# A change to a kernel

A Trainium2 kernel in raw Bass. Each change is traced through the code before it is run; then its result is given, and at the end why.

## The inputs

From the reference program:

~~~python
D_MODEL = 1024
BATCH = 1
SEQ = 256
DEPTH = 1
D_MIX = D_MODEL
CONV_WIDTH = D_MIX // 2
CONV_GROUPS = 8
CONV_K = 3
GLA_WIDTH = D_MIX - CONV_WIDTH
GLA_HEADS = 4
GLA_DV = GLA_WIDTH // GLA_HEADS
GLA_DK = GLA_DV // 2
GLA_RANK = 16
GLA_NORMALIZER = 16.0
GLA_CHUNK = 64
N_EXPERTS = 32
TOP_K = 4
D_FF = D_MODEL
SWIGLU_LIMIT = 7.0
SWIGLU_ALPHA = 1.702
MOE_BLOCK = 256
RMS_EPS = 1e-5
D_IN = 3 * CONV_WIDTH + 2 * GLA_HEADS * GLA_DK + 2 * GLA_WIDTH + GLA_RANK
kernel_name = "hybrid_conv_gla_moe_block"
_drawn_inputs = setup_inputs
def setup_inputs(seed: int = 0) -> dict:
    key = jax.random.key(seed)
    ks = jax.random.split(key, 17)
    f32 = jnp.float32
    def nrm(k, shape, scale):
        return jax.random.normal(k, shape, f32) * scale
    return {
        "x": nrm(ks[0], (BATCH, SEQ, D_MODEL), 1.0),
        "norm_mix_g": 1.0 + nrm(ks[1], (DEPTH, D_MODEL), 0.02),
        "w_in": nrm(ks[2], (DEPTH, D_MODEL, D_IN), D_MODEL ** -0.5),
        "conv_w": nrm(ks[3], (DEPTH, CONV_K, CONV_WIDTH), CONV_K ** -0.5),
        "w_gk_up": nrm(ks[4], (DEPTH, GLA_RANK, GLA_HEADS * GLA_DK), GLA_RANK ** -0.5),
        "b_gk_up": nrm(ks[5], (DEPTH, GLA_HEADS * GLA_DK), 0.1),
        "gla_norm_g": 1.0 + nrm(ks[6], (DEPTH, GLA_DV), 0.02),
        "w_out": nrm(ks[7], (DEPTH, D_MIX, D_MODEL), D_MIX ** -0.5),
        "norm_ffn_g": 1.0 + nrm(ks[8], (DEPTH, D_MODEL), 0.02),
        "w_router": nrm(ks[9], (DEPTH, D_MODEL, N_EXPERTS), D_MODEL ** -0.5),
        "b_router": nrm(ks[10], (DEPTH, N_EXPERTS), 0.01),
        "w_gate_up": nrm(ks[11], (DEPTH, N_EXPERTS, D_MODEL, 2 * D_FF), D_MODEL ** -0.5),
        "b_gate_up": nrm(ks[12], (DEPTH, N_EXPERTS, 2 * D_FF), 0.02),
        "w_down": nrm(ks[13], (DEPTH, N_EXPERTS, D_FF, D_MODEL), D_FF ** -0.5),
        "b_down": nrm(ks[14], (DEPTH, N_EXPERTS, D_MODEL), 0.02),
        "norm_final_g": 1.0 + nrm(ks[15], (D_MODEL,), 0.02),
    }
def setup_inputs(seed=0):
    import zlib
    import numpy as np
    out = dict(_drawn_inputs(seed))
    spreads = {}
    factors = {'gla_norm_g': 3.248,
     'b_router': 2.917,
     'b_gate_up': 6.225,
     'b_down': 7.204,
     'norm_final_g': 2.868}
    for name, (base, spread) in spreads.items():
        noise = np.random.default_rng([zlib.crc32(name.encode()), seed]).standard_normal(out[name].shape)
        drawn = base * np.exp(spread * noise) if base else spread * noise
        out[name] = jnp.asarray(drawn.astype(out[name].dtype))
    for name, factor in factors.items():
        out[name] = (out[name] * factor).astype(out[name].dtype)
    return out
~~~

## The kernel

This version passes the check below. Parts that the changes do not touch are left out, as marked.

~~~python
import numpy as np
import concourse.bass as bass
from concourse import mybir
from contextlib import ExitStack
P = 128
D = 1024
T = 256
TT = T // P
KT = D // P
CONV = 512
CT = CONV // P
TAPS = 3
HEADS = 4
DK = 64
DV = 128
PAIRS = HEADS // 2
CH = 64
# ... lines 18 to 20 left out
E = 32
TOP = 4
F = 1024
# ... lines 24 to 26 left out
SLOTS = 64
# ... lines 28 to 31 left out
assert SPLITS == 4
NCOLS = 2 + 1 + TAPS * CT + KT
FFN0 = 2 + 1 + TAPS * CT
CHUNK = 4096
RING = 6
# ... lines 37 to 50 stand in the diff
          w_router, b_router, w_gate_up, b_gate_up, w_down, b_down, norm_final_g, out):
    f32 = mybir.dt.float32
# ... lines 53 to 57 left out
    ds = bass.ds
    x_v = x[0].rearrange("(t p) d -> p t d", p=P)
    out_v = out[0].rearrange("(t p) d -> p t d", p=P)
# ... lines 61 to 67 stand in the diff
    ctx = ExitStack()
    with ctx:
        def sb(name, shape, dt=f32, scope=ctx):
            return scope.enter_context(nc.sbuf_tensor(name, shape, dt))
        def sem(name):
            return ctx.enter_context(nc.semaphore(name))
        ring = sb("ring", [P, RING, CHUNK])
        xs = sb("x_sb", [P, TT, D])
        g_bc = sb("g_bc", [P, D])
# ... lines 77 to 83 stand in the diff
        ss = sb("ss", [P, TT])
        var = sb("var", [P, TT])
# ... lines 86 to 89 left out
        rank1 = sb("rank1", [P, TT, E])
        bias_t = sb("bias_t", [P, 2, F // P, E])
# ... lines 92 to 102 stand in the diff
        gffn_bc = rb("gffn_bc", [P, D])
        wr = rb("wr", [P, KT, E])
        wr_g = rb("wr_g", [P, KT, E])
# ... lines 106 to 126 left out
        def mb(name, shape, dt=f32):
# ... lines 128 to 150 left out
        sil = mb("sil", [P, HEADS, T])
        state = mb("state", [P, NCH - 1, PAIRS, 2, DV])
        sc = mb("sc", [P, TT, HEADS, P])
        reset = mb("reset", [P, PAIRS * NCH, CH])
        u_t = mb("u_t", [P, CT, T])
# ... lines 156 to 181 stand in the diff
        start.close()
        y_out = sb("y_out", [P, TT, D])
        bank = [ctx.enter_context(nc.psum_tensor(f"bank{i}", [P, 512], f32)) for i in range(8)]
        y_ps = [[bank[4 + 2 * t + n] for n in range(2)] for t in range(TT)]
# ... lines 186 to 191 left out
        s_slot = [sem(f"slot{i}_loaded") for i in range(RING)]
        s_used = sem("chunk_used")
# ... lines 194 to 200 left out
        s_rr = sem("rsqrt_refined")
# ... lines 202 to 232 left out
        s_h2 = sem("h2_ready")
        s_bt = sem("bias_transposed")
        s_btk = sem("bias_t_ready")
        s_lg = sem("logits_ready")
# ... lines 237 to 247 left out
        s_table = sem("table_ready")
        s_be = sem("bias_picked")
# ... lines 250 to 277 stand in the diff
        s_out = sem("out_stored")
        s_dve = sem("dve_step")
# ... lines 280 to 285 left out
        def chunk_view(c, k):
            return ring[:, slot_of(c), :].rearrange("p (k n) -> p k n", k=k)
# ... lines 288 to 294 stand in the diff
            for t in range(TT):
                sp.dma_start(xs[:, t, :], x_v[:, t, :]).then_inc(s_x[t], 16)
            sp.dma_start(rows[0:2, :], b_gk_up[0].rearrange("(a p) -> a p", p=P)).then_inc(s_small, 16)
            sp.dma_start(rows[2:3, :], gla_norm_g).then_inc(s_small, 16)
# ... lines 299 to 301 left out
            sp.dma_start(rows[FFN0:NCOLS, :], norm_ffn_g[0].rearrange("(a p) -> a p", p=P)).then_inc(s_small, 16)
            sp.dma_start(wgu[:, :, :], w_gk_up[0].rearrange("r (a p) -> r a p", p=P)).then_inc(s_small, 16)
            for c in range(MIX_CHUNKS):
                if c >= RING:
                    sp.wait_ge(s_used, c - RING + 1)
                if c < WO:
                    src = win_v[:, :, col0[c]:col0[c] + 512]
                else:
                    src = wout_v[:, :, (c - WO) * 512:(c - WO + 1) * 512]
                sp.dma_start(chunk_view(c, KT), src).then_inc(s_slot[slot_of(c)], 16)
            def load_item(it, e):
# ... lines 313 to 325 stand in the diff
            n = sp.value_load(n_items[0:1, 0:1], min_val=E, max_val=E + EXTRA)
            with sp.If(n > E):
                with sp.Fori(E, n) as it:
                    sp.wait_ge(s_table, 1)
                    e = sp.value_load(table[0:1, ds(it, 1)], min_val=0, max_val=E - 1)
                    load_item(it, e)
            for t in range(TT):
                sp.wait_ge(s_fin, t + 1)
                sp.dma_start(out_v[:, t, :], y_out[:, t, :]).then_inc(s_out, 16)
            sp.wait_ge(s_out, 16 * TT)
        @block.gpsimd
        def _(pool):
            steps = [0]
            def link(ins):
                steps[0] += 1
                ins.then_inc(s_pool, 1)
                pool.wait_ge(s_pool, steps[0])
            link(pool.memset(ident[:, :], 0.0))
            link(pool.affine_select(out=ident[:, :], in_=ident[:, :], compare_op=ALU.not_equal, fill=1.0,
                                    base=0, pattern=[[-1, P]], channel_multiplier=1))
# ... lines 346 to 352 left out
            link(pool.memset(reset[:, :, :], 1.0))
            pool.affine_select(out=reset[:, :, :], in_=reset[:, :, :], compare_op=ALU.is_gt, fill=0.0,
# ... lines 355 to 364 stand in the diff
                           channel_multiplier=0, allow_small_or_imprecise_dtypes=True))
            link(pool.iota(boff_c[:, :], pattern=[[P, BLOCKS - 1]], base=P,
                           channel_multiplier=0, allow_small_or_imprecise_dtypes=True))
            link(pool.iota(exp_c[:, :], pattern=[[0, 1]], base=0,
                           channel_multiplier=1, allow_small_or_imprecise_dtypes=True))
            link(pool.iota(extra1[:, :], pattern=[[1, EXTRA]], base=1,
                           channel_multiplier=0, allow_small_or_imprecise_dtypes=True))
            link(pool.memset(table_f[:, :], 0.0))
            pool.iota(table_f[:, 0:E], pattern=[[1, E]], base=0,
                      channel_multiplier=0, allow_small_or_imprecise_dtypes=True).then_inc(s_const, 1)
            for t in range(TT):
                pool.wait_ge(s_sck, 2 * (t + 1))
                pool.affine_select(out=sc[:, t, :, :], in_=sc[:, t, :, :], compare_op=ALU.is_ge, fill=0.0,
                                   base=0, pattern=[[0, HEADS], [1, P]], channel_multiplier=-1).then_inc(s_mask, 1)
        @block.scalar
        def _(act_e):
# ... lines 381 to 386 left out
            def rsqrt(norm, t):
# ... lines 388 to 391 left out
                act_e.activation(rstd[:, t:t + 1], lnv[:, t:t + 1], ACT.Exp, scale=-0.5).then_inc(s_rs, 1)
# ... lines 393 to 408 left out
            def keep(n):
                what, i = PROJ[n]
                src = bank[n % 4]
# ... lines 412 to 421 left out
                act_e.copy(o, src_ap).then_inc(s_pk, 1)
# ... lines 423 to 427 left out
            act_e.activation(lb[:, :, :], la[:, :, :], ACT.Exp, scale=-1.0).then_inc(s_sp, 1)
# ... lines 429 to 432 left out
            act_e.activation(e_pos[:, :, :], lb[:, :, :], ACT.Exp, scale=1.0 / NORMALIZER).then_inc(s_ex, 1)
            act_e.activation(e_neg[:, :, :], lb[:, :, :], ACT.Exp, scale=-1.0 / NORMALIZER).then_inc(s_ex, 1)
            act_e.activation(e_rem[:, :, :], gk[:, :, :], ACT.Exp, scale=1.0 / NORMALIZER).then_inc(s_ex, 1)
# ... lines 436 to 438 left out
            act_e.activation(sil[:, :, :], g_t[:, :, :], ACT.Exp, scale=-1.0).then_inc(s_sg, 1)
# ... lines 440 to 445 left out
            for i in range(2):
                act_e.wait_ge(s_ms, i + 1)
                o = o_r[:, 2 * i:2 * i + 2, :]
                act_e.activation(o, bank[5 + i][:, :].rearrange("p (a t) -> p a t", a=2), ACT.Ln,
                                 scale=1.0 / DV, bias=eps_c[:, 0:1]).then_inc(s_ol, 1)
                act_e.wait_ge(s_ol, i + 1)
                act_e.activation(o, o, ACT.Exp, scale=-0.5).then_inc(s_or, 1)
            act_e.wait_ge(s_yconv, 2)
            act_e.wait_ge(s_wr, 1)
            act_e.dma_start(bgu[:, :], b_gate_up[0]).then_inc(s_bias, 16)
            for i in range(SPLITS):
                act_e.dma_start(bdn[i * E:(i + 1) * E, :], b_down[0]).then_inc(s_bias, 16)
            for t in range(TT):
# ... lines 459 to 470 left out
                if t == 0:
                    act_e.wait_ge(s_bias, 16 * (1 + SPLITS))
                    act_e.copy(bdn_sp[:, :], bdn[:, :]).then_inc(s_bh, 1)
# ... lines 474 to 477 left out
            act_e.preload_act_table_set("sigmoid_and_others")
            act_e.wait_ge(s_bt, 1)
# ... lines 480 to 556 stand in the diff
                square_sum(t, y_out[:, t, :])
                rsqrt(2, t)
        @block.vector
        def _(dve):
            steps = [0]
            def link(ins):
                steps[0] += 1
                ins.then_inc(s_dve, 1)
                dve.wait_ge(s_dve, steps[0])
            def rstd_of(norm, t):
# ... lines 567 to 569 left out
                dve.tensor_scalar(var[:, c], ss[:, c], 1.0 / D, EPS, ALU.mult, ALU.add).then_inc(s_var, 1)
                dve.wait_ge(s_rs, n + 1)
                dve.tensor_tensor(tmp2[:, c], rstd[:, c], rstd[:, c], ALU.mult).then_inc(s_rr, 1)
                dve.wait_ge(s_rr, 4 * n + 1)
                dve.tensor_tensor(tmp2[:, c], tmp2[:, c], var[:, c], ALU.mult).then_inc(s_rr, 1)
                dve.wait_ge(s_rr, 4 * n + 2)
                dve.tensor_scalar(tmp2[:, c], tmp2[:, c], -0.5, 1.5, ALU.mult, ALU.add).then_inc(s_rr, 1)
                dve.wait_ge(s_rr, 4 * n + 3)
                dve.tensor_tensor(rstd[:, c], rstd[:, c], tmp2[:, c], ALU.mult).then_inc(s_rr, 1)
                dve.wait_ge(s_rr, 4 * n + 4)
            dve.wait_ge(s_small_t, 1)
            dve.tensor_copy(gmix_c[:, :], bank[4][:, 0:KT]).then_inc(s_cols, 1)
            for t in range(TT):
                rstd_of(0, t)
                dve.tensor_scalar(h_row[:, t, :], xs[:, t, :], rstd[:, t:t + 1], None, ALU.mult).then_inc(s_h, 1)
# ... lines 585 to 609 left out
            dve.tensor_tensor(gk_c, lb_c[:, :, CH - 1:CH].broadcast_to([P, PAIRS * NCH, CH]), lb_c,
                              ALU.subtract).then_inc(s_cs, 1)
            dve.wait_ge(s_pk, 2)
            dve.wait_ge(s_ex, 1)
            dve.scalar_tensor_tensor(out=q_dec[:, :, :], in0=qk[:, 0, :, :], scalar=DK ** -0.5, in1=e_pos[:, :, :],
                                     op0=ALU.mult, op1=ALU.mult).then_inc(s_dec, 1)
            dve.wait_ge(s_ex, 2)
            for a in range(2):
                r = slice(DK * a, DK * (a + 1))
                dve.tensor_tensor(k_dec[r, :, a, :], qk[r, 1, :, :], e_neg[r, :, :], ALU.mult).then_inc(s_dec, 1)
# ... lines 620 to 623 left out
            def keep_scores(t):
                dve.wait_ge(s_sc, t + 1)
                src = bank[5 + t][:, :].rearrange("p (h c) -> p h c", h=HEADS)
# ... lines 627 to 629 left out
            for n in range(NCH - 1):
                dve.wait_ge(s_kv, n + 1)
                kv = bank[(6, 7, 4)[n]][:, :].rearrange("p (a b v) -> p a b v", a=PAIRS, b=2)
                for b in range(2):
# ... lines 634 to 636 left out
                    else:
                        for a in range(PAIRS):
                            last = (n + 1) * CH - 1
# ... lines 640 to 651 left out
            for i in range(2):
# ... lines 653 to 656 left out
                for j in range(TAPS):
                    for c in range(2 * i, 2 * i + 2):
                        w = cols[:, 3 + j * CT + c:4 + j * CT + c]
                        src = u_pad[:, c, j:j + T]
# ... lines 661 to 666 left out
            for i in range(2):
# ... lines 668 to 671 left out
                dve.tensor_tensor(y_t[:, CT + 2 * i:CT + 2 * i + 2, :], o_r[:, r, :], sil[:, r, :],
                                  ALU.mult).then_inc(s_ygla, 1)
            for i in range(2):
                r = slice(2 * i, 2 * i + 2)
                dve.wait_ge(s_pj, 12 + i)
                dve.tensor_tensor(y_t[:, r, :], two_tiles(11 + i), conv[:, r, :], ALU.mult).then_inc(s_yconv, 1)
            dve.wait_ge(s_late, 16 * 3)
            dve.tensor_tensor(wr_g[:, :, :], wr[:, :, :],
                              cols[:, FFN0:NCOLS].rearrange("p (k a) -> p k a", a=1).broadcast_to([P, KT, E]),
                              ALU.mult).then_inc(s_wr, 1)
            for t in range(TT):
# ... lines 683 to 687 left out
                dve.scalar_tensor_tensor(out=h2[:, t, :], in0=xs[:, t, :], scalar=rstd[:, t:t + 1],
                                         in1=gffn_bc[:, :], op0=ALU.mult, op1=ALU.mult).then_inc(s_h2, 1)
                if t == 0:
                    dve.wait_ge(s_bh, 1)
                    for i in (1, 3):
                        r = slice(i * E, (i + 1) * E)
                        dve.tensor_tensor(bdn_sp[r, :], bdn[r, :], bdn_sp[r, :], ALU.subtract).then_inc(s_bl, 1)
            dve.wait_ge(s_lg, 1)
# ... lines 696 to 702 left out
            dve.tensor_tensor(ex[:, :, :], lg[:, :, :], lmax[:, :, 0:1].broadcast_to([P, TT, E]),
                              ALU.subtract).then_inc(s_lgk, 1)
# ... lines 705 to 720 left out
            link(dve.scalar_tensor_tensor(out=rank1[:, :, :], in0=bank[5][:, 0:TT * E].rearrange("p (t e) -> p t e", t=TT),
                                          scalar=1.0, in1=chosen[:, :, :], op0=ALU.add, op1=ALU.mult))
            dve.wait_ge(s_le, 1)
            link(dve.tensor_tensor(ex[:, :, :], ex[:, :, :], chosen[:, :, :], ALU.mult))
            link(dve.tensor_reduce(ngt[:, :], ex[:, :, :], AX.X, ALU.add))
            link(dve.reciprocal(ngt[:, :], ngt[:, :]))
# ... lines 727 to 737 stand in the diff
                                      rank1[:, t, ds(e, 1)], None, ALU.is_equal)
# ... lines 739 to 748 stand in the diff
                            .broadcast_to([P, TT, SPLITS, E])).then_inc(s_gtk, 1)
            dve.wait_ge(s_pref, 1)
# ... lines 751 to 763 left out
            dve.wait_ge(s_gt, 1)
            gates_ps = bank[6][:, 0:T].rearrange("e (t p) -> e t p", t=TT)
# ... lines 766 to 796 stand in the diff
                    dve.wait_ge(s_ul, it * 2 + (h + 1))
                    dve.wait_ge(s_gl, it * 2 + (h + 1))
                    dve.scalar_tensor_tensor(out=u_lim[:, :, :], in0=u_lim[:, :, :], scalar=1.0,
                                             in1=g_lim[:, :, :], op0=ALU.add, op1=ALU.mult).then_inc(s_um, 1)
# ... lines 801 to 856 stand in the diff
                rstd_of(2, t)
                if t == 0:
                    dve.wait_ge(s_gfin, 16)
                dve.scalar_tensor_tensor(out=y_out[:, t, :], in0=xs[:, t, :], scalar=rstd[:, t:t + 1],
                                         in1=g_bc[:, :], op0=ALU.mult, op1=ALU.mult).then_inc(s_fin, 1)
        @block.tensor
        def _(pe):
            mm = nc.tensor.matmul
            pe.wait_ge(s_const, 1)
            pe.wait_ge(s_gmix, 16)
            nc.tensor.transpose(bank[4][:, 0:KT], gmix_row[:, :], ident[0:KT, 0:KT]).then_inc(s_small_t, 1)
# ... lines 868 to 876 left out
            def project(n):
                what, i = PROJ[n]
                dst = bank[n % 4]
# ... lines 880 to 886 left out
                if i == 0:
                    pe.wait_ge(s_slot[slot_of(what)], 16)
# ... lines 889 to 898 left out
                if i == 1:
                    pe.wait_ge(s_pj, n + 1)
                    pe.sem_inc(s_used, 1)
# ... lines 902 to 904 left out
            nc.tensor.transpose(bank[4][:, 0:NCOLS], rows[:, :], ident[0:NCOLS, 0:NCOLS]).then_inc(s_small_t, 1)
# ... lines 906 to 941 left out
            for i in range(2):
                dst = bank[(7, 4)[i]]
                for h in range(2 * i, 2 * i + 2):
                    for t in range(TT):
                        c0 = (h % 2) * T + t * P
# ... lines 947 to 964 left out
            def out_project(t, n):
                w = chunk_view(WO + n, KT)
                if t == 0:
                    pe.wait_ge(s_slot[slot_of(WO + n)], 32)
# ... lines 969 to 994 left out
            logits(0)
            pe.wait_ge(s_op, 4)
# ... lines 997 to 1003 stand in the diff
            ins.then_inc(s_bt, 1)
            pe.wait_ge(s_cho, 1)
            pe.wait_ge(s_const, 3)
            mm(bank[5][:, 0:E], before[:, :], chosen[:, 0, :], start=True, stop=True)
            mm(bank[5][:, E:2 * E], before[:, :], chosen[:, 1, :], start=True, stop=False)
# ... lines 1009 to 1016 left out
            mm(bank[7][0:1, 64:64 + nb], ones[0:E, 0:1], more[:, :], start=True, stop=True).then_inc(s_pref, 1)
            pe.wait_ge(s_gtk, 2)
            for t in range(TT):
                ins = nc.tensor.transpose(bank[6][:, t * P:(t + 1) * P],
                                          gates4[:, t, :, :].rearrange("p a e -> p (a e)"), ident[:, :])
            ins.then_inc(s_gt, 1)
            def gather(tiles=range(KT)):
# ... lines 1024 to 1030 stand in the diff
            pe.wait_ge(s_p, 1)
            gather(range(KT // 2))
            pe.wait_ge(s_hot, 1)
# ... lines 1034 to 1038 left out
            ins.then_inc(s_mixed, 1)
            gather(range(KT // 2, KT))
            for a in range(2):
                for b in range(nb):
                    ins = mm(bank[1][0:1, a * EXTRA:(a + 1) * EXTRA],
                             exp_c[:, 0:1] if a == 0 else boff_c[:, b:b + 1], hot[:, b, :],
                             start=b == 0, stop=b == nb - 1)
            ins.then_inc(s_tab, 1)
            pe.wait_ge(s_items, 2)
# ... lines 1048 to 1144 stand in the diff
            products(final, last=True)
_INS = ["x", "norm_mix_g", "w_in", "conv_w", "w_gk_up", "b_gk_up", "gla_norm_g", "w_out", "norm_ffn_g",
        "w_router", "b_router", "w_gate_up", "b_gate_up", "w_down", "b_down", "norm_final_g"]
# ... lines 1148 to 1162 left out
~~~

## The check

Each version is built for the chip and then run in the instruction-level simulator with its race detector on. The run must end, and the outputs must be finite and agree with the reference within bounds. A version can fail by a data race, a semaphore race, a deadlock, NaN or inf, wrong values, a read of memory that it has not written, or a refusal by the build. The simulator fills memory that was never written with NaN and refuses most reads of bytes that still belong to an earlier tile.

## Change 1, to the kernel above

~~~diff
--- before.py
+++ after.py
@@ -37,14 +37,7 @@
 MIX_CHUNKS = 8
 QK, VV, GG, UU, CC, BB, WO = range(7)
 ITEM_CHUNKS = 6
-UNIT = 1024
-UNITS = ITEM_CHUNKS * CHUNK // UNIT
-WHOLE = (7, 12, 16, 18)
-SPLIT = [u for u in range(UNITS) if u not in WHOLE]
-BUFS = 4
-assert len(SPLIT) % BUFS == 0
-FREED = [u for u in SPLIT if u % 4 != 3]
-AHEAD = sum(u % 4 != 3 for u in SPLIT[-BUFS:])
+HALF = 512
 def slot_of(chunk):
     return chunk % RING
 def build(nc, x, norm_mix_g, w_in, conv_w, w_gk_up, b_gk_up, gla_norm_g, w_out, norm_ffn_g,
@@ -61,7 +54,7 @@
     win_v = w_in[0].rearrange("(k p) n -> p k n", p=P)
     wout_v = w_out[0].rearrange("(k p) n -> p k n", p=P)
     wr_v = w_router[0].rearrange("(k p) n -> p k n", p=P)
-    gu_v = w_gate_up[0].rearrange("e (k p) n -> p e k n", p=P)
+    gu_v = w_gate_up[0].rearrange("e (k p) (a h n) -> p e k a h n", p=P, a=2, h=2)
     dn_v = w_down[0].rearrange("e (k p) n -> p e k n", p=P)
     col0 = {UU: 0, BB: CONV, CC: 2 * CONV, QK: 3 * CONV, VV: 4 * CONV, GG: 5 * CONV}
     GKLOW0 = 6 * CONV
@@ -77,7 +70,6 @@
         ident = sb("ident", [P, P])
         ones = sb("ones", [P, P])
         before = sb("before", [P, P])
-        fold = sb("fold", [P, SLOTS])
         slot1 = sb("slot1", [P, BLOCKS, P])
         eps_c = sb("eps_c", [P, 1])
         one_c = sb("one_c", [P, 1])
@@ -92,11 +84,9 @@
         bias_e = sb("bias_e", [P, 2, F // P])
         table = sb("table", [1, 2 * TABLE], i32)
         n_items = sb("n_items", [1, 2], i32)
-        router = ExitStack()
         mixer = ExitStack()
-        late = ExitStack()
         def rb(name, shape, dt=f32):
-            return sb(name, shape, dt, router)
+            return sb(name, shape, dt)
         h_t = rb("h_t", [P, KT, T])
         h_row = rb("h_row", [P, TT, D])
         y_t = h_row[:, :, :].rearrange("p t (k n) -> p (t k) n", n=T)
@@ -156,26 +146,20 @@
         u_pad = mb("u_pad", [P, CT, T + TAPS - 1])
         conv = mb("conv", [P, CT, T])
         mixer.close()
-        bgu = sb("bgu", [E, 2 * F], f32, late)
-        bdn = sb("bdn", [P, D], f32, late)
-        late.close()
-        router.close()
-        w_hi = sb("w_hi", [P, BUFS, UNIT], f32r)
-        w_lo = sb("w_lo", [P, BUFS, UNIT], f32r)
-        z_hi = sb("z_hi", [P, D], f32r)
-        z_lo = sb("z_lo", [P, D], f32r)
+        bgu = sb("bgu", [E, 2 * F])
+        bdn = sb("bdn", [P, D])
+        z = sb("z", [P, HALF])
         h2 = sb("h2", [P, TT, D])
-        x_sp = sb("x_sp", [P, KT, 2, SLOTS], f32r)
-        p_row = sb("p_row", [P, TT, P], f32r)
+        x_t = sb("x_t", [P, KT, SLOTS])
+        p_row = sb("p_row", [P, TT, P])
         gate_c = sb("gate_c", [P, TT])
-        up_sb = sb("up_sb", [P, 2, 512])
+        gu_sb = sb("gu_sb", [P, 2, HALF])
         gu_b = sb("gu_b", [P, 2, 4, SLOTS])
         g_lim = sb("g_lim", [P, 4, SLOTS])
         u_lim = sb("u_lim", [P, 4, SLOTS])
         g_sig = sb("g_sig", [P, 4, SLOTS])
-        act = sb("act", [P, 4, SLOTS])
-        a_sp = sb("a_sp", [P, F // P, 2, SLOTS], f32r)
-        p_t = sb("p_t", [P, T], f32r)
+        act = sb("act", [P, F // P, SLOTS])
+        p_t = sb("p_t", [P, T])
         gate_s = sb("gate_s", [P, 1])
         start = ExitStack()
         bdn_sp = sb("bdn_sp", [P, D], f32r, start)
@@ -250,28 +234,21 @@
         s_gt = sem("gates_transposed")
         s_gtk = sem("gates_t_ready")
         s_mixed = sem("router_space_free")
-        s_free = sem("split_buffer_free")
-        s_hi = sem("w_hi_ready")
-        s_lo = sem("w_lo_ready")
         s_p = sem("p_row_ready")
         s_xg = sem("x_gathered")
-        s_xh = sem("x_high_ready")
-        s_xs = sem("x_split")
+        s_xt = sem("x_t_ready")
         s_pt = sem("p_transposed")
         s_ptk = sem("p_t_ready")
-        s_up = sem("up_kept")
-        s_gu = sem("gate_up_folded")
+        s_guk = sem("gate_up_kept")
+        s_gu = sem("gate_up_transposed")
         s_gur = sem("gate_up_biased")
         s_gl = sem("gate_limited")
         s_ul = sem("up_limited")
         s_um = sem("up_times_gate")
         s_sig = sem("sigmoid_ready")
         s_av = sem("activation_ready")
-        s_ah = sem("activation_high_ready")
-        s_a = sem("activation_split")
-        s_dn = sem("down_first_ready")
-        s_zh = sem("z_hi_ready")
-        s_zl = sem("z_lo_ready")
+        s_dn = sem("down_ready")
+        s_z = sem("z_ready")
         s_y = sem("item_added")
         s_x3 = sem("x3_ready")
         s_fin = sem("out_ready")
@@ -288,7 +265,7 @@
         def item_slot(j):
             return slot_of(MIX_CHUNKS + j)
         def item_loaded(it, j):
-            return (it + (MIX_CHUNKS + j) // RING + 1) * 16
+            return (it + 1) * (32 if j < 4 else 16) + 16 * ((MIX_CHUNKS + j) // RING)
         block = ctx.enter_context(nc.Block())
         @block.sync
         def _(sp):
@@ -313,13 +290,14 @@
                 for j in range(ITEM_CHUNKS):
                     sp.wait_ge(s_used, it * ITEM_CHUNKS + (MIX_CHUNKS + j - RING + 1))
                     if j < 4:
-                        c0 = (j % 2) * F + (j // 2) * 512
-                        src = gu_v[:, ds(e, 1), :, c0:c0 + 512].rearrange("p e k n -> p (e k) n")
-                        dst = ring[:, item_slot(j), :].rearrange("p (k n) -> p k n", k=KT)
+                        dst = ring[:, item_slot(j), :].rearrange("p (k a n) -> p k a n", k=4, a=2)
+                        for a in range(2):
+                            src = gu_v[:, ds(e, 1), 4 * (j % 2):4 * (j % 2) + 4, a, j // 2, :].rearrange("p e k n -> p (e k) n")
+                            sp.dma_start(dst[:, :, a, :], src).then_inc(s_slot[item_slot(j)], 16)
                     else:
                         src = dn_v[:, ds(e, 1), 4 * (j - 4):4 * (j - 3), :].rearrange("p e k n -> p (e k) n")
                         dst = ring[:, item_slot(j), :].rearrange("p (k n) -> p k n", k=4)
-                    sp.dma_start(dst, src).then_inc(s_slot[item_slot(j)], 16)
+                        sp.dma_start(dst, src).then_inc(s_slot[item_slot(j)], 16)
             with sp.Fori(0, E) as it:
                 load_item(it, it)
             sp.wait_ge(s_items, 1)
@@ -355,10 +333,6 @@
                                base=0, pattern=[[0, PAIRS * NCH], [1, CH]], channel_multiplier=0).then_inc(s_const, 1)
             link(pool.affine_select(out=before[:, :], in_=ones[:, :], compare_op=ALU.is_gt, fill=0.0,
                                     base=0, pattern=[[1, P]], channel_multiplier=-1))
-            link(pool.memset(fold[:, :], 0.0))
-            for off in (0, SLOTS):
-                link(pool.affine_select(out=fold[:, :], in_=fold[:, :], compare_op=ALU.not_equal, fill=1.0,
-                                        base=-off, pattern=[[-1, SLOTS]], channel_multiplier=1))
             link(pool.iota(slot1[:, :, :], pattern=[[SLOTS, BLOCKS], [0, 2], [1, SLOTS]], base=1,
                            channel_multiplier=0, allow_small_or_imprecise_dtypes=True))
             link(pool.iota(block_c[:, :], pattern=[[SLOTS, BLOCKS - 1]], base=SLOTS,
@@ -480,77 +454,32 @@
             act_e.copy(bias_t[:, :, :, :].rearrange("p a f e -> p (a f e)"), bank[2][:, :]).then_inc(s_btk, 1)
             def keep_gathered(it):
                 act_e.wait_ge(s_xg, it + 1)
-                act_e.copy(x_sp[:, :, 0, :], bank[3][:, :].rearrange("p (k s) -> p k s", k=KT)).then_inc(s_xh, 1)
-            def hi(it, u):
-                i = SPLIT.index(u)
-                j = u // 4
-                act_e.wait_ge(s_slot[item_slot(j)], item_loaded(it, j))
-                v = SPLIT[i - BUFS]
-                back = 0 if i >= BUFS else 1
-                if v % 4 == 3:
-                    act_e.wait_ge(s_used, it * ITEM_CHUNKS + (MIX_CHUNKS + v // 4 + 1 - back * ITEM_CHUNKS))
-                else:
-                    act_e.wait_ge(s_free, it * len(FREED) + (AHEAD + FREED.index(v) + 1 - back * len(FREED)))
-                act_e.copy(w_hi[:, i % BUFS, :], ring[:, item_slot(j), (u % 4) * UNIT:(u % 4 + 1) * UNIT]).then_inc(s_hi, 1)
-            def high_parts(it, last):
-                def keep_up(c):
-                    act_e.wait_ge(s_used, it * ITEM_CHUNKS + (MIX_CHUNKS + c + 1))
-                    act_e.wait_ge(s_gu, it * 4 + (c + 1))
-                    act_e.copy(up_sb[:, c % 2, :], bank[c % 2][:, :]).then_inc(s_up, 1)
+                act_e.copy(x_t[:, :, :], bank[3][:, :].rearrange("p (k s) -> p k s", k=KT)).then_inc(s_xt, 1)
+            def evacuate(it, last):
+                def keep_gate_up(h):
+                    act_e.wait_ge(s_used, it * ITEM_CHUNKS + (MIX_CHUNKS + 2 * h + 2))
+                    act_e.copy(gu_sb[:, h, :], bank[h][:, :]).then_inc(s_guk, 1)
                 def sigmoid(h):
                     act_e.wait_ge(s_gl, it * 2 + (h + 1))
                     act_e.activation(g_sig[:, :, :], g_lim[:, :, :], ACT.Sigmoid, scale=ALPHA).then_inc(s_sig, 1)
-                def act_high(h):
-                    act_e.wait_ge(s_av, it * 2 + (h + 1))
-                    act_e.copy(a_sp[:, 4 * h:4 * h + 4, 0, :], act[:, :, :]).then_inc(s_ah, 1)
-                for u in (4, 5, 6):
-                    hi(it, u)
-                keep_up(0)
-                hi(it, 8)
                 act_e.wait_ge(s_pt, it + 1)
                 act_e.copy(p_t[:, :], bank[3][:, 0:T])
                 act_e.copy(gate_s[:, :], bank[3][:, T:T + 1]).then_inc(s_ptk, 1)
-                for u in (9, 10, 11):
-                    hi(it, u)
-                keep_up(1)
-                for u in (13, 14, 15):
-                    hi(it, u)
+                keep_gate_up(0)
                 sigmoid(0)
-                keep_up(2)
-                hi(it, 17)
-                act_high(0)
-                hi(it, 19)
-                hi(it, 20)
-                keep_up(3)
-                hi(it, 21)
+                keep_gate_up(1)
                 sigmoid(1)
-                hi(it, 22)
-                act_high(1)
-                hi(it, 23)
+                act_e.wait_ge(s_ptk, it + 1)
+                act_e.wait_ge(s_dn, it + 1)
+                act_e.activation(z[:, :], bank[0][:, :], ACT.Copy, scale=gate_s[:, 0:1]).then_inc(s_z, 1)
                 if not last:
-                    for u in SPLIT[:BUFS - 1]:
-                        hi(it + 1, u)
-                for i, nn in enumerate((1, 0)):
-                    if i == 0:
-                        act_e.wait_ge(s_dn, it + 1)
-                        act_e.wait_ge(s_ptk, it + 1)
-                    else:
-                        act_e.wait_ge(s_used, it * ITEM_CHUNKS + (MIX_CHUNKS + ITEM_CHUNKS))
-                    act_e.activation(z_hi[:, nn * 512:(nn + 1) * 512], bank[nn][:, :], ACT.Copy,
-                                     scale=gate_s[:, 0:1]).then_inc(s_zh, 1)
-                if not last:
-                    hi(it + 1, SPLIT[BUFS - 1])
                     keep_gathered(it + 1)
-            act_e.wait_ge(s_lg, 1)
-            for u in SPLIT[:BUFS]:
-                hi(0, u)
             keep_gathered(0)
-            act_e.wait_ge(s_mixed, 2)
             act_e.wait_ge(s_items, 2)
             final = act_e.value_load(n_items[0:1, 1:2], min_val=E - 1, max_val=E + EXTRA - 1)
             with act_e.Fori(0, final) as it:
-                high_parts(it, last=False)
-            high_parts(final, last=True)
+                evacuate(it, last=False)
+            evacuate(final, last=True)
             act_e.preload_act_table_set("natural_log_exp_and_others")
             for t in range(TT):
                 act_e.wait_ge(s_x3, TT + t + 1)
@@ -727,11 +656,6 @@
             dve.tensor_tensor(gates[:, :, :], ex[:, :, :],
                               ngt[:, :].rearrange("p (t a) -> p t a", a=1).broadcast_to([P, TT, E]), ALU.mult).then_inc(s_gtk, 1)
             dve.wait_ge(s_gtk, 1)
-            def lo(it, u):
-                i = SPLIT.index(u)
-                dve.wait_ge(s_hi, it * len(SPLIT) + (i + 1))
-                dve.tensor_tensor(w_lo[:, i % BUFS, :], ring[:, item_slot(u // 4), (u % 4) * UNIT:(u % 4 + 1) * UNIT],
-                                  w_hi[:, i % BUFS, :], ALU.subtract).then_inc(s_lo, 1)
             def place_slots(e, boff):
                 for t in range(TT):
                     dve.tensor_scalar(p_row[:, t, :], slot1[:, :, :].rearrange("p b s -> p (b s)")[:, ds(boff, P)],
@@ -739,10 +663,6 @@
                 dve.tensor_copy(gate_c[:, :], gates[:, :, ds(e, 1)].rearrange("p t e -> p (t e)")).then_inc(s_p, 1)
             def pick_bias(e):
                 dve.tensor_copy(bias_e[:, :, :], bias_t[:, :, :, ds(e, 1)].rearrange("p a f e -> p a (f e)")).then_inc(s_be, 1)
-            def low_gathered(it):
-                dve.wait_ge(s_xh, it + 1)
-                dve.tensor_tensor(x_sp[:, :, 1, :], bank[3][:, :].rearrange("p (k s) -> p k s", k=KT),
-                                  x_sp[:, :, 0, :], ALU.subtract).then_inc(s_xs, 1)
             dve.wait_ge(s_const, 3)
             place_slots(0, 0)
             dve.tensor_copy(gates4[:, :, :, :], gates[:, :, :].rearrange("p t (a e) -> p t a e", a=1)
@@ -766,31 +686,27 @@
             link(dve.tensor_copy(gates_t[:, :, :], gates_ps))
             r = slice(2 * E, P)
             dve.tensor_tensor(gates_t[r, :, :], gates_ps[r, :, :], gates_t[r, :, :], ALU.subtract).then_inc(s_gtk, 1)
-            lo(0, SPLIT[0])
             dve.wait_ge(s_items, 2)
             final = dve.value_load(n_items[0:1, 1:2], min_val=E - 1, max_val=E + EXTRA - 1)
             dve.wait_ge(s_tab, 1)
             for a in range(2):
                 link(dve.tensor_copy(table_f[0:1, a * TABLE + E:a * TABLE + E + EXTRA], bank[1][0:1, a * EXTRA:(a + 1) * EXTRA]))
             dve.tensor_copy(table[0:1, :], table_f[0:1, :]).then_inc(s_table, 1)
-            low_gathered(0)
             dve.wait_ge(s_table, 1)
-            dve.sem_inc(s_mixed, 1)
+            dve.wait_ge(s_mixed, 1)
             dve.wait_ge(s_btk, 1)
             pick_bias(0)
-            dve.wait_ge(s_mixed, 2)
-            dve.sem_inc(s_gur, 1)
-            def low_parts(it, last):
+            def activate(it, last):
                 def biased(h):
-                    dve.wait_ge(s_gu, it * 4 + (2 + 2 * h + 2))
+                    dve.wait_ge(s_gu, it * 2 + (h + 1))
                     if h == 0:
                         dve.wait_ge(s_be, it + 1)
                     dve.tensor_tensor(gu_b[:, :, :, :],
-                                      bank[2][:, :].rearrange("p (a f s) -> p a f s", a=2, f=4),
+                                      bank[2][:, :].rearrange("p (f a s) -> p a f s", a=2, f=4),
                                       bias_e[:, :, 4 * h:4 * h + 4].rearrange("p a (f s) -> p a f s", s=1)
                                       .broadcast_to([P, 2, 4, SLOTS]), ALU.add).then_inc(s_gur, 1)
                 def limited(h):
-                    dve.wait_ge(s_gur, it * 2 + (h + 2))
+                    dve.wait_ge(s_gur, it * 2 + (h + 1))
                     dve.tensor_scalar(g_lim[:, :, :], gu_b[:, 0, :, :], LIMIT, None, ALU.min).then_inc(s_gl, 1)
                     dve.tensor_scalar(u_lim[:, :, :], gu_b[:, 1, :, :], LIMIT, -LIMIT, ALU.min, ALU.max).then_inc(s_ul, 1)
                 def multiplied(h):
@@ -801,56 +717,25 @@
                 def activated(h):
                     dve.wait_ge(s_sig, it * 2 + (h + 1))
                     dve.wait_ge(s_um, it * 2 + (h + 1))
-                    dve.tensor_tensor(act[:, :, :], g_sig[:, :, :], u_lim[:, :, :], ALU.mult).then_inc(s_av, 1)
-                def low_activated(h):
-                    dve.wait_ge(s_ah, it * 2 + (h + 1))
-                    dve.tensor_tensor(a_sp[:, 4 * h:4 * h + 4, 1, :], act[:, :, :], a_sp[:, 4 * h:4 * h + 4, 0, :],
-                                      ALU.subtract).then_inc(s_a, 1)
-                for u in (4, 5, 6, 8, 9):
-                    lo(it, u)
+                    dve.tensor_tensor(act[:, 4 * h:4 * h + 4, :], g_sig[:, :, :], u_lim[:, :, :], ALU.mult).then_inc(s_av, 1)
                 if not last:
                     dve.wait_ge(s_pt, it + 1)
                     e_next = dve.value_load(table[0:1, ds(it + 1, 1)], min_val=0, max_val=E - 1)
                     b_next = dve.value_load(table[0:1, ds(it + (TABLE + 1), 1)], min_val=0, max_val=(BLOCKS - 1) * P)
                     place_slots(e_next, b_next)
-                for u in (10, 11, 13, 14):
-                    lo(it, u)
-                biased(0)
-                limited(0)
-                multiplied(0)
-                lo(it, 15)
-                activated(0)
-                lo(it, 17)
-                low_activated(0)
-                for u in (19, 20, 21):
-                    lo(it, u)
-                biased(1)
-                limited(1)
-                multiplied(1)
-                activated(1)
-                low_activated(1)
-                lo(it, 22)
-                lo(it, 23)
+                for h in range(2):
+                    biased(h)
+                    limited(h)
+                    multiplied(h)
+                    activated(h)
                 if not last:
                     pick_bias(e_next)
-                    for u in SPLIT[:BUFS - 1]:
-                        lo(it + 1, u)
-                for i, nn in enumerate((1, 0)):
-                    dve.wait_ge(s_zh, it * 2 + (i + 1))
-                    dve.scalar_tensor_tensor(out=z_lo[:, nn * 512:(nn + 1) * 512], in0=bank[nn][:, :],
-                                             scalar=gate_s[:, 0:1], in1=z_hi[:, nn * 512:(nn + 1) * 512],
-                                             op0=ALU.mult, op1=ALU.subtract).then_inc(s_zl, 1)
-                if not last:
-                    lo(it + 1, SPLIT[BUFS - 1])
-                    low_gathered(it + 1)
-            for u in SPLIT[1:BUFS]:
-                lo(0, u)
             with dve.Fori(0, final) as it:
-                low_parts(it, last=False)
-            low_parts(final, last=True)
-            for i, nn in enumerate((1, 0)):
-                for t in range(TT):
-                    dve.wait_ge(s_y, final + (i * TT + t + 1))
+                activate(it, last=False)
+            activate(final, last=True)
+            for t in range(TT):
+                for nn in range(2):
+                    dve.wait_ge(s_y, final + (2 * t + nn + 1))
                     c = slice(nn * 512, (nn + 1) * 512)
                     dve.tensor_tensor(xs[:, t, c], xs[:, t, c], y_ps[t][nn][:, :], ALU.add).then_inc(s_x3, 1)
             for t in range(TT):
@@ -997,7 +882,6 @@
             pe.sem_inc(s_used, 2)
             transpose_x(1)
             logits(1).then_inc(s_lg, 1)
-            pe.sem_inc(s_free, AHEAD)
             pe.wait_ge(s_bias, 16 * (1 + SPLITS))
             for i in range(2 * F // P):
                 ins = nc.tensor.transpose(bank[2][:, i * E:(i + 1) * E], bgu[:, i * P:(i + 1) * P], ident[0:E, 0:E])
@@ -1024,7 +908,7 @@
                 for k in tiles:
                     for t in range(TT):
                         ins = mm(bank[3][:, k * SLOTS:(k + 1) * SLOTS], h2[:, t, k * P:(k + 1) * P],
-                                 p_row[:, t, 0:SLOTS].bitcast(f32), start=t == 0, stop=t == TT - 1)
+                                 p_row[:, t, 0:SLOTS], start=t == 0, stop=t == TT - 1)
                 if k == KT - 1:
                     ins.then_inc(s_xg, 1)
             pe.wait_ge(s_h2, 2)
@@ -1048,97 +932,73 @@
             final = pe.value_load(n_items[0:1, 1:2], min_val=E - 1, max_val=E + EXTRA - 1)
             pe.wait_ge(s_table, 1)
             pe.wait_ge(s_btk, 1)
-            pe.sem_inc(s_gu, 2)
             def products(it, last):
-                def unit(u, frees=False, between=None):
-                    j, uu = u // 4, u % 4
-                    slot = ring[:, item_slot(j), uu * UNIT:(uu + 1) * UNIT]
-                    if u in WHOLE:
-                        if uu == 0:
-                            pe.wait_ge(s_slot[item_slot(j)], item_loaded(it, j))
-                        parts = [slot]
-                    else:
-                        i = SPLIT.index(u)
-                        pe.wait_ge(s_lo, it * len(SPLIT) + (i + 1))
-                        parts = [w_hi[:, i % BUFS, :], w_lo[:, i % BUFS, :]]
-                    whole = u in WHOLE
-                    def stationary(ap):
-                        return ap.bitcast(f32) if whole else ap
-                    if j < 4:
-                        for kk in range(2):
-                            k = 2 * uu + kk
-                            lhs = stationary(x_sp[:, k, :, :].rearrange("p a s -> p (a s)"))
-                            for q, w in enumerate(parts):
-                                ins = mm(bank[j % 2][:, :], lhs, w[:, kk * 512:(kk + 1) * 512],
-                                         start=k == 0 and q == 0, stop=k == KT - 1 and q == len(parts) - 1)
-                    else:
-                        k = 4 * (j - 4) + uu
-                        lhs = stationary(a_sp[:, k, :, :].rearrange("p a s -> p (a s)"))
-                        for nn in (0, 1) if between else (1, 0):
-                            for q, w in enumerate(parts):
-                                ins = mm(bank[nn][:, :], lhs, w[:, nn * 512:(nn + 1) * 512],
-                                         start=k == 0 and q == 0, stop=k == KT - 1 and q == len(parts) - 1)
-                            if k == KT - 1 and nn == 1:
-                                ins.then_inc(s_dn, 1)
-                            if between and nn == 0:
-                                between()
-                    if frees:
+                def gate_up(j, ks):
+                    h = j // 2
+                    w = ring[:, item_slot(j), :].rearrange("p (k a n) -> p k a n", k=4, a=2)
+                    if 0 in ks:
+                        pe.wait_ge(s_slot[item_slot(j)], item_loaded(it, j))
+                    for kk in ks:
+                        k = 4 * (j % 2) + kk
+                        for a in range(2):
+                            ins = mm(bank[h][a * SLOTS:(a + 1) * SLOTS, :], x_t[:, k, :], w[:, kk, a, :],
+                                     start=k == 0, stop=k == KT - 1)
+                    if 3 in ks:
                         ins.then_inc(s_used, 1)
-                    elif not whole:
-                        ins.then_inc(s_free, 1)
-                def chunk(j):
-                    for uu in range(4):
-                        unit(4 * j + uu, frees=uu == 3)
-                def fold_up(c):
-                    pe.wait_ge(s_up, it * 4 + (c + 1))
-                    if c % 2 == 0:
-                        pe.wait_ge(s_gur, it * 2 + (c // 2 + 1))
+                def down(j, ks):
+                    w = ring[:, item_slot(j), :].rearrange("p (k a n) -> p k a n", k=4, a=2)
+                    if 0 in ks:
+                        pe.wait_ge(s_slot[item_slot(j)], item_loaded(it, j))
+                    for kk in ks:
+                        k = 4 * (j - 4) + kk
+                        for a in range(2):
+                            ins = mm(bank[0][a * SLOTS:(a + 1) * SLOTS, :], act[:, k, :], w[:, kk, a, :],
+                                     start=k == 0, stop=k == KT - 1)
+                    if k == KT - 1:
+                        ins.then_inc(s_dn, 1)
+                        pe.wait_ge(s_dn, it + 1)
+                        pe.sem_inc(s_used, 1)
+                    elif 3 in ks:
+                        ins.then_inc(s_used, 1)
+                def turn(h):
+                    pe.wait_ge(s_guk, it * 2 + (h + 1))
+                    if h == 1:
+                        pe.wait_ge(s_gur, it * 2 + 1)
                     for f in range(4):
-                        o = (c % 2) * 4 * SLOTS + f * SLOTS
-                        ins = mm(bank[2][:, o:o + SLOTS], up_sb[:, c % 2, f * P:(f + 1) * P], fold[:, :],
-                                 start=True, stop=True)
+                        ins = nc.tensor.transpose(bank[2][:, f * P:(f + 1) * P], gu_sb[:, h, f * P:(f + 1) * P], ident[:, :])
                     ins.then_inc(s_gu, 1)
-                pe.wait_ge(s_xs, it + 1)
-                chunk(0)
+                pe.wait_ge(s_xt, it + 1)
+                gate_up(0, range(4))
                 for t in range(TT):
-                    nc.tensor.transpose(bank[3][:, t * P:(t + 1) * P], p_row[:, t, :].bitcast(f32), ident[:, :])
+                    nc.tensor.transpose(bank[3][:, t * P:(t + 1) * P], p_row[:, t, :], ident[:, :])
                 for t in range(TT):
-                    ins = mm(bank[3][:, T:T + 1], p_row[:, t, :].bitcast(f32), gate_c[:, t:t + 1],
+                    ins = mm(bank[3][:, T:T + 1], p_row[:, t, :], gate_c[:, t:t + 1],
                              start=t == 0, stop=t == TT - 1)
                 ins.then_inc(s_pt, 1)
-                unit(4)
-                unit(5)
-                fold_up(0)
-                unit(6)
-                unit(7, frees=True)
-                unit(8)
-                unit(9)
-                fold_up(1)
-                unit(10)
-                unit(11, frees=True)
-                unit(12)
-                unit(13)
-                fold_up(2)
-                unit(14)
-                unit(15, frees=True)
-                pe.wait_ge(s_a, it * 2 + 1)
-                unit(16, between=lambda: fold_up(3))
-                unit(17)
-                unit(18)
-                unit(19, frees=True)
-                pe.wait_ge(s_a, it * 2 + 2)
-                chunk(5)
+                gate_up(1, range(4))
+                gate_up(2, range(0, 2))
+                turn(0)
+                gate_up(2, range(2, 4))
+                gate_up(3, range(4))
+                pe.wait_ge(s_av, it * 2 + 1)
+                down(4, range(0, 2))
+                turn(1)
+                down(4, range(2, 4))
                 if not last:
                     pe.wait_ge(s_p, it + 2)
                     pe.wait_ge(s_ptk, it + 1)
-                    gather()
-                for i, nn in enumerate((1, 0)):
-                    pe.wait_ge(s_zl, it * 2 + (i + 1))
-                    for t in range(TT):
-                        for q, z in enumerate((z_hi, z_lo)):
-                            ins = mm(y_ps[t][nn][:, :], p_t[:, t * P:(t + 1) * P], z[:, nn * 512:(nn + 1) * 512],
-                                     start=False, stop=False, skip_group_check=True)
-                        if last or (t, nn) == (TT - 1, 0):
+                    gather(range(KT // 2))
+                pe.wait_ge(s_av, it * 2 + 2)
+                down(5, range(4))
+                if not last:
+                    gather(range(KT // 2, KT))
+                pe.wait_ge(s_z, it + 1)
+                for t in range(TT):
+                    for nn in range(2):
+                        r = slice(nn * SLOTS, (nn + 1) * SLOTS)
+                        ins = mm(y_ps[t][nn][:, :], p_t[r, t * P:(t + 1) * P], z[r, :],
+                                 start=False, stop=False, skip_group_check=True)
+                        if last or (t, nn) == (TT - 1, 1):
                             ins.then_inc(s_y, 1)
             with pe.Fori(0, final) as it:
                 products(it, last=False)
~~~

### Trace

1. The diff, in order.
   - Constants: the unit and split bookkeeping goes; `HALF = 512` comes.
   - `gu_v` gains axes `a h n`. `fold` goes.
   - The scopes `router` and `late` go, so `h_t`, `h_row`, `bgu` and `bdn` become permanent.
   - New f32 tiles are `z`, `x_t`, `gu_sb`, and `act` with 8 tiles; `p_row` and `p_t` turn f32.
   - Semaphores `s_xt`, `s_guk` and `s_z` come, and the split ones go.
   - `item_loaded` has a new formula, and gate/up chunks load by two DMAs.
   - ACT: `evacuate`. DVE: `activate`, waiting on `s_mixed` at 1. PE: `gate_up`, `down`, `turn`, and y products on 64-row halves.

2. Ring counts. Item chunk j uses slot (8+j)%6: 2, 3, 4, 5, 0, 1. Mixer chunks 0 to 7 give slots 0 and 1 two loads (32) and slots 2 to 5 one load (16). For j=0 the formula gives 32(it+1)+16: 48 at it=0, 80 at it=1. The slot received 16+32 and then 16+64. For j=4 it gives 16(it+1)+32 = 48 at it=0, and the slot received 32+16. Each wait is for the full sum, of both DMAs for a gate/up chunk. A reload waits `s_used` ≥ 6it+j+3, so no load of a slot overlaps an earlier one that is still unconsumed.

3. Does the layout agree? Chunk j carries k = 4(j%2)..+3, both a, and h = j//2. The destination view is `(k a n)` with 4·2·512 = 4096. PE reads `w[:, kk, a, :]` into `bank[j//2]`, with k = 4(j%2)+kk. `(a h n)` puts gate in columns 0..1023 and up after, which matches `bias_t` with its axis 2, F//P. Down chunks hold k·1024 columns, viewed as a=2, n=512. These agree.

4. PSUM groups with M=64. The a=0 output lies on partitions 0–63 and a=1 on 64–127 of one bank, and their k loops interleave with `start=k == 0`. Would one start clear the other's bits? The Trainium skill's PSUM page says the clear covers bank × written quadrants, and that groups in different quadrants are independent. Quadrants 0,1 against 2,3 do not touch. Different column tiles may share a bank. The sums hold.

5. `turn(h)` transposes [a·64+s, 128 features] into `bank[2]` at f·128+a·64+s. `biased` reads `"p (f a s) -> p a f s"` and adds `bias_e[:, a, 4h+f]`. `act[:, 4h+f, :]` then holds features 128(4h+f)+p, the order in which `down` takes k. Correct.

6. y products. `z[r, :]` with r = 64nn.. is half nn of the output, since `down` puts a there. Does `p_t[64:128]` hold the same slots? `slot1` has pattern `[0, 2]`, so the 128 columns of `p_row` are two copies of 64 slots, and the transpose gives both halves. `gate_s` is doubled alike. Operands share start partition 0 or 64. The row tiles differ, and that page forbids two row tiles in one bank at once. nn=0 always goes to banks 4 and 6, nn=1 to 5 and 7, so no bank receives both halves' tiles. Accumulation stays `start=False`, as it was.

7. Waits on bank 0. Item 0: gate_up(0), gate_up(1), then `s_used` = 10, which `keep_gate_up(0)` awaits (0+8+2). `turn(0)` waits `s_guk` ≥ 1, so `down(4)` overwrites bank 0 only after the copy. ACT reads it after `s_dn` ≥ 1, and PE passes `s_z` ≥ 1 before item 1's gate_up(0). Bank 1: `keep_gate_up(1)` waits 12, and `turn(1)` waits `s_guk` ≥ 2 before any later write there. The table sums in bank 1 are read before `s_table`, which PE awaits.

8. Bank 2. `turn(0)` in item 0 follows `s_btk`. `turn(1)` waits `s_gur` ≥ 1. `turn(0)` of item 1 follows `s_av` ≥ 2, which implies `s_gur` = 2. The removed pre-increments of `s_gu` and `s_gur` match the changed waits `it*2+h+1`.

9. Bank 3 and `x_t`. PE awaits `s_xt` before transposing `p_row` there; the next gather awaits `s_ptk`. `keep_gathered(it+1)` waits `s_xg`, raised by the k=7 matmul, later in PE program order than every `x_t` read. The skill's TensorE page says matmuls complete in program order, so the overwrite is safe. The two gather halves use disjoint columns, each pair closed before the next start.

10. Reused SBUF. `z` is rewritten after `s_dn` ≥ it+2, behind the y products; `p_t` after `s_pt` ≥ it+2; `gu_sb` after `s_used` counts of the next item; `act` after the next `s_gu`. `g_lim` is rewritten after `activated(0)` awaited `s_sig`. `gate_s` is read after ACT's own wait on `s_ptk`. `p_row` and `gate_c` change only after `s_pt`.

11. Is anything circular? ACT, item it: s_pt, chunks 0–1, s_gl, chunks 2–3, s_gl, s_dn, s_xg. PE: s_xt, s_slot, s_guk, s_av, s_guk, s_gur, s_p, s_ptk, s_av, s_z. DVE: s_pt, s_gu, s_sig, s_gu, s_sig. Every PE wait has a producer whose needs PE has already issued; the gather stands before `s_z`, while ACT wants `s_xg` after z. `down(5)` awaits its own `s_dn`, then raises `s_used`: six per item.

12. Final counts. `s_y` gains one per Fori item and four in the last; DVE waits final+1..final+4 in order (t, nn), the order PE issues. Each bank is read only after its product.

13. Addresses. `bgu` and `bdn` keep their place over the mixer region; `z` through `gate_s` now follow: 37.9 KiB from `bgu` roughly, plus `start` or `y_out` (8 KiB). The printed mixer tiles alone are 28.7 KB and many more are left out, while ring, h_t and h_row have not moved; no total can be formed, but nothing printed suggests an excess. Do any of these overwrite live mixer data? `h2[:, t, :]` is written after tile t's part of the out-projection; the rest of `z` through `gate_s` come later. The `start` tile `bdn_sp` shifts by several KiB within the overlay, and its printed writers run after the last reads of the mixer's tiles. With `router` permanent, the removed `s_mixed` ≥ 2 waits guarded nothing still shared.

14. Weighing. No fault was met. The riskiest new access is the 64-row y product on partitions 64–127 into banks 5 and 7; it closes by the doubled `slot1` pattern and the fixed bank per nn. The next is the interleaved column-half groups, closed by separate quadrants. What remains is the check's treatment of those groups and the unprinted allocations. The forecast is that the version passes.

Verdict before the run: it passes the check (chance of passing: 80 in 100).

### Result

The version passed the check. It also gave the right result on a Trainium2 chip.

## Why change 1 passed

A near version failed with a data race:

~~~text
RaceCondition: Single-core race (core 0)
WRITE(h_t) without proper synchronization with prior op WRITE(h2) which is DVE instruction #76, but this WRITE is only synchronized with DVE instructions through #71.
Prior Instruction I-645 : DVE TensorScalarPtr wait:S[rsqrt_refined]>=12 out=[dt.float32@h2_set:[[2048, 128], [1, 1024]]] in=[dt.float32@x_sb_set:[[2048, 128], [1, 1024]], dt.float32@rstd_set:[[2, 128], [1, 1]], dt.float32@gffn_bc_set:[[1024, 128], [1, 1024]]] op0=AluOpType.mult reverse0=False op1=AluOpType.mult reverse1=False apply_transpose=False is_tensor_scalar_addr=False is_scalar_tensor_tensor=True is_tensor_tensor_scan=False negate_second_output=False  update:S[h2_ready]++1
[cut]
~~~

From that version to this one:

~~~diff
--- before.py
+++ after.py
@@ -85,9 +85,7 @@
         table = sb("table", [1, 2 * TABLE], i32)
         n_items = sb("n_items", [1, 2], i32)
-        router = ExitStack()
         mixer = ExitStack()
-        late = ExitStack()
         def rb(name, shape, dt=f32):
-            return sb(name, shape, dt, router)
+            return sb(name, shape, dt)
         h_t = rb("h_t", [P, KT, T])
         h_row = rb("h_row", [P, TT, D])
@@ -149,8 +147,6 @@
         conv = mb("conv", [P, CT, T])
         mixer.close()
-        bgu = sb("bgu", [E, 2 * F], f32, late)
-        bdn = sb("bdn", [P, D], f32, late)
-        late.close()
-        router.close()
+        bgu = sb("bgu", [E, 2 * F])
+        bdn = sb("bdn", [P, D])
         z = sb("z", [P, HALF])
         h2 = sb("h2", [P, TT, D])
~~~

The change could most easily have broken in SBUF placement. `h_t` takes 8 KiB per partition. In the kernel before the change, `router.close()` released it, but `w_hi` and `w_lo` (16 KiB each) and `z_hi` and `z_lo` (4 KiB each) came next, so `h2` began 40 KiB past the start of `h_t`.

Those buffers are gone. The near version kept `router.close()` and put the 2 KiB `z` first, so by declaration order `h2` covers 2 to 10 KiB of the released space, on top of `h_t`. Its message names that pair: a `h_t` write is ordered only through DVE instruction #71, while the `h2` write is #76. The wait `rsqrt_refined>=12` equals 4·2+4, which makes #76 the write of `h2[:, 0, :]`. The later writer is cut off; likely it copies transposed rows into `h_t` for `logits`.

Here `return sb(name, shape, dt)` keeps `h_t` for the whole kernel, and `bgu`, `bdn`, `z` and `h2` lie after it. The deciding rule comes from the message: a write over bytes that another engine has written needs proper synchronization with that earlier write. The scopes in the code decide which bytes are shared.

The y products hold because `slot1` doubles the slots and each half keeps its own banks.

The trace in hindsight. The forecast was right. Steps 2 to 12 recount correctly and close the semaphores, banks and layouts. Step 13 treats placement and notes "With `router` permanent", but it never tests `h2` against `h_t`, the pair that raced in the near version.

In step 13 these are false. "37.9 KiB from `bgu` roughly": the tiles from `bgu` to `gate_s` sum to 37 KiB plus 12 bytes before padding. "h_t and h_row have not moved": `fold`, `[P, SLOTS]` or 256 bytes per partition, was declared ahead of them and is gone.

Its space total rested on left-out lines. The result settles that doubt, and the check's acceptance of the column-half groups.

To carry over. When large buffers are removed after a scope has been closed, recompute the offset of each later tile against the closed scope's tiles, and check that those still written or read are ordered with the new tile or kept out of the scope.
